# A change to a kernel

A Trainium2 kernel in Tile. Each change is traced through the code before it is run; then its result is given, and at the end why.

## The inputs

From the reference program:

~~~python
D_MODEL = 1024
BATCH = 1
SEQ = 1024
DEPTH = 2
HEAD_DIM = 64
N_GROUPS = 4
GROUP_WIDTH = D_MODEL // N_GROUPS
N_GROUP_HEADS = GROUP_WIDTH // HEAD_DIM
N_IN_SLICES = 13
D_IN = N_IN_SLICES * GROUP_WIDTH
D_FF = 4 * D_MODEL
CONV_WIDTH = 4
RG_LRU_C = 8.0
RET_CHUNK = 128
HGRN_CHUNK = 64
SB_BLOCK = 128
ROPE_BASE = 10000.0
LN_EPS = 1e-5
NORM_EPS = 1e-6
GATE_FLOOR = 1e-30
DEEPNORM_ALPHA = (2 * DEPTH) ** 0.25
DEEPNORM_BETA = (8 * DEPTH) ** -0.25
kernel_name = "hybrid_rglru_retention_stickbreak_hgrn2"
_drawn_inputs = setup_inputs
def setup_inputs(seed: int = 0) -> dict:
    key = jax.random.key(seed)
    ks = jax.random.split(key, 24)
    f32 = jnp.float32
    nrm = lambda k, shape, s: jax.random.normal(k, shape, f32) * s
    lam_u = jax.random.uniform(ks[10], (DEPTH, GROUP_WIDTH), f32, minval=0.9, maxval=0.999)
    lam_p = lam_u ** (1.0 / RG_LRU_C)
    return {
        "x": jax.random.normal(ks[0], (BATCH, SEQ, D_MODEL), f32),
        "ln_in_g": 1.0 + nrm(ks[1], (D_MODEL,), 0.02),
        "ln_in_b": nrm(ks[2], (D_MODEL,), 0.02),
        "w_in": nrm(ks[3], (DEPTH, D_MODEL, D_IN), D_MODEL ** -0.5),
        "conv_w": nrm(ks[4], (DEPTH, CONV_WIDTH, GROUP_WIDTH), CONV_WIDTH ** -0.5),
        "conv_b": nrm(ks[5], (DEPTH, GROUP_WIDTH), 0.02),
        "rg_wa": nrm(ks[6], (DEPTH, N_GROUP_HEADS, HEAD_DIM, HEAD_DIM), HEAD_DIM ** -0.5),
        "rg_ba": nrm(ks[7], (DEPTH, N_GROUP_HEADS, HEAD_DIM), 0.1),
        "rg_wx": nrm(ks[8], (DEPTH, N_GROUP_HEADS, HEAD_DIM, HEAD_DIM), HEAD_DIM ** -0.5),
        "rg_bx": nrm(ks[9], (DEPTH, N_GROUP_HEADS, HEAD_DIM), 0.1),
        "rg_lambda": jnp.log(lam_p) - jnp.log1p(-lam_p),
        "ret_norm_g": 1.0 + nrm(ks[11], (DEPTH, GROUP_WIDTH), 0.02),
        "hgrn_lb_logits": nrm(ks[12], (DEPTH, GROUP_WIDTH), 0.5),
        "hgrn_norm_g": 1.0 + nrm(ks[13], (DEPTH, GROUP_WIDTH), 0.02),
        "w_out": nrm(ks[14], (DEPTH, D_MODEL, D_MODEL), D_MODEL ** -0.5 * DEEPNORM_BETA),
        "ln1_g": 1.0 + nrm(ks[15], (DEPTH, D_MODEL), 0.02),
        "ln1_b": nrm(ks[16], (DEPTH, D_MODEL), 0.02),
        "w_up": nrm(ks[17], (DEPTH, D_MODEL, D_FF), D_MODEL ** -0.5),
        "w_down": nrm(ks[18], (DEPTH, D_FF, D_MODEL), D_FF ** -0.5 * DEEPNORM_BETA),
        "ln2_g": 1.0 + nrm(ks[19], (DEPTH, D_MODEL), 0.02),
        "ln2_b": nrm(ks[20], (DEPTH, D_MODEL), 0.02),
    }
def setup_inputs(seed=0):
    import zlib
    import numpy as np
    out = dict(_drawn_inputs(seed))
    spreads = {}
    factors = {'conv_b': 3.026, 'rg_ba': 8.0, 'rg_bx': 8.0, 'ret_norm_g': 8.0, 'hgrn_norm_g': 8.0}
    for name, (base, spread) in spreads.items():
        noise = np.random.default_rng([zlib.crc32(name.encode()), seed]).standard_normal(out[name].shape)
        drawn = base * np.exp(spread * noise) if base else spread * noise
        out[name] = __import__('jax').numpy.asarray(drawn.astype(out[name].dtype))
    for name, factor in factors.items():
        out[name] = (out[name] * factor).astype(out[name].dtype)
    return out
~~~

## The kernel

This version passes the check below. Parts that the changes do not touch are left out, as marked.

~~~python
from contextlib import ExitStack, nullcontext
import numpy as np
import concourse.bass as bass
import concourse.tile as tile
from concourse import mybir
from concourse._compat import with_exitstack
F32 = mybir.dt.float32
F32R = mybir.dt.float32r
BF16 = mybir.dt.bfloat16
U8 = mybir.dt.uint8
I32 = mybir.dt.int32
AF = mybir.ActivationFunctionType
ALU = mybir.AluOpType
AX = mybir.AxisListType
P = 128
S = 1024
DM = 1024
DEPTH = 2
KT = DM // P
NT = S // P
GW = 256
NH = 4
DH = 64
DFF = 4096
LN_EPS = 1e-5
NORM_EPS = 1e-6
GATE_FLOOR = 1e-30
ALPHA = (2 * DEPTH) ** 0.25
LEVELS = (1, 2, 4, 8, 16, 32)
NRAW, NW, NM, NZ = 2, 4, 13, 13
NPG, NPS, NPT, NPO = 3, 2, 2, 1
(A_X, A_G, R_Q, R_K, R_V, R_G, S_Q, S_K, S_V, D_Q, D_F, D_V, D_G) = range(13)
R_CW, R_CB, R_BA, R_BX, R_LAM, R_RG, R_HG, R_LB, N_ROWS = 0, 16, 20, 24, 28, 32, 36, 40, 44
@with_exitstack
def trunk_kernel(ctx, tc, x, ln_in_g, ln_in_b, w_in, conv_w, conv_b, rg_wa, rg_ba, rg_wx, rg_bx, rg_lambda,
# ... lines 36 to 38 left out
    V, A, T = nc.vector, nc.scalar, nc.tensor
    cpool = ctx.enter_context(tc.tile_pool(name="const", bufs=1))
    big = ctx.enter_context(tc.tile_pool(name="big", bufs=1))
    mid = ctx.enter_context(tc.tile_pool(name="mid", bufs=1))
    sm = ctx.enter_context(tc.tile_pool(name="small", bufs=8))
    pg = ctx.enter_context(tc.tile_pool(name="pg", bufs=NPG, space=bass.MemoryType.PSUM))
    pm = ctx.enter_context(tc.tile_pool(name="pm", bufs=1, space=bass.MemoryType.PSUM))
    dpool = ctx.enter_context(tc.tile_pool(name="spill", bufs=1, space=bass.MemoryType.DRAM))
    AHEAD = 3
    FIRST = ((0, 1), (1, 2), (2, 4), (4, 6), (6, 8))
    PROD = lambda s, n: t_m(s, n)
    def t_act(dt, shape, nm):
        return big.tile(shape, dt, tag="act", name=nm, bufs=8)
    def t_raw(nm):
        return big.tile([P, 1024], F32, tag="wraw", name=nm, bufs=NRAW)
    def t_w(nm):
        return big.tile([P, 1024], F32R, tag="w", name=nm, bufs=2 * NW)
    def t_z(shape, nm, dt=F32):
        return big.tile(shape, dt, tag="z", name=nm, bufs=NZ)
    def t_u(dt, shape, nm):
        return big.tile(shape, dt, tag="u", name=nm, bufs=4)
    def t_m(shape, nm):
        return mid.tile(shape, F32, tag="m", name=nm, bufs=NM)
    def t_s(shape, nm):
        return sm.tile(shape, F32, tag="s", name=nm, bufs=10)
    def p_g():
        return pg.tile([P, 512], F32, tag="g", name="pg")
    def p_s():
        return pm.tile([P, 512], F32, tag="s", name="ps", bufs=NPS)
    def p_t():
        return pm.tile([P, 512], F32, tag="t", name="pt", bufs=NPT)
    def p_o():
        return pm.tile([P, 512], F32, tag="o", name="po", bufs=NPO)
    def weave(*gens):
        gens = list(gens)
        while gens:
            gens = [g for g in gens if next(g, g) is not g]
    def boost():
        return tc.high_priority()
    K = {}
    K["eps"] = cpool.tile([P, 1], F32, name="eps")
    V.memset(K["eps"], LN_EPS)
    A.activation(t_s([P, 1], "warm"), K["eps"], AF.Sqrt)
    def bcast_rows(vec):
        t = t_z([P, DM], "lnp")
        nc.sync.dma_start(out=t, in_=vec.rearrange("(o d) -> o d", o=1).to_broadcast([P, DM]))
        return t
    def rsqrt_small(var, scale, eps, n, nm):
        ve = t_s([P, n], nm + "ve")
        V.tensor_scalar(out=ve, in0=var, scalar1=scale, scalar2=eps, op0=ALU.mult, op1=ALU.add)
        r, t = t_s([P, n], nm + "r"), t_s([P, n], nm + "t")
        V.tensor_scalar(out=r.bitcast(I32), in0=ve.bitcast(I32), scalar1=1, scalar2=None, op0=ALU.logical_shift_right)
        V.tensor_scalar(out=r.bitcast(I32), in0=r.bitcast(I32), scalar1=-1.0, scalar2=float(0x5F3759DF),
                        op0=ALU.mult, op1=ALU.add)
        for _ in range(3):
            V.tensor_tensor(out=t, in0=r, in1=r, op=ALU.mult)
            V.scalar_tensor_tensor(out=t, in0=t, scalar=-0.5, in1=ve, op0=ALU.mult, op1=ALU.mult)
            V.scalar_tensor_tensor(out=r, in0=t, scalar=1.5, in1=r, op0=ALU.add, op1=ALU.mult)
        return r
    def ln_stats(zs):
        n = len(zs)
        st, mv = t_s([P, n, 2, 6], "lnst"), t_s([P, n, 2], "lnmv")
        for i, z in enumerate(zs):
            for j in range(2):
                V.bn_stats(out=st[:, i, j, :], in_=z[:, 512 * j:512 * j + 512])
# ... lines 104 to 106 left out
        A.activation(r, var, AF.Sqrt, bias=K["eps"])
        V.tensor_scalar(out=ve, in0=var, scalar1=LN_EPS, scalar2=-0.5, op0=ALU.add, op1=ALU.mult)
        V.reciprocal(out=r, in_=r)
        V.tensor_tensor(out=t, in0=r, in1=r, op=ALU.mult)
        V.tensor_tensor(out=t, in0=t, in1=ve, op=ALU.mult)
        V.scalar_tensor_tensor(out=r, in0=t, scalar=1.5, in1=r, op0=ALU.add, op1=ALU.mult)
        return mv[:, :, 0], r
    def ln_unit(zs):
        mean, r = ln_stats(zs)
        for i, z in enumerate(zs):
            V.tensor_scalar(out=z, in0=z, scalar1=mean[:, i:i + 1], scalar2=r[:, i:i + 1], op0=ALU.subtract,
                            op1=ALU.mult)
    def ln_full(z, gb, bb, dst, last, eng):
        mean, r = ln_stats([z])
        if last:
            for i in range(2):
                c = slice(512 * i, 512 * i + 512)
                V.scalar_tensor_tensor(out=z[:, c], in0=z[:, c], scalar=mean, in1=gb[:, c], op0=ALU.subtract,
                                       op1=ALU.mult)
                V.scalar_tensor_tensor(out=z[:, c], in0=z[:, c], scalar=r, in1=bb[:, c], op0=ALU.mult, op1=ALU.add)
                nc.sync.dma_start(out=dst[:, c], in_=z[:, c])
        else:
            nb = t_s([P, 1], "lnnb")
            V.scalar_tensor_tensor(out=nb, in0=mean, scalar=-1.0, in1=r, op0=ALU.mult, op1=ALU.mult)
            A.activation(z, z, AF.Identity, scale=r, bias=nb)
            eng.tensor_tensor(out=z, in0=z, in1=gb, op=ALU.mult)
            nc.gpsimd.tensor_tensor(out=z, in0=z, in1=bb, op=ALU.add)
            nc.sync.dma_start(out=dst, in_=z)
    class Act:
        def __init__(self, nm):
            self.hi = [[None] * 2 for _ in range(2)]
            self.lo = [[None] * 2 for _ in range(2)]
            self.nm = nm
        def alloc(self, half, g):
            if self.hi[half][g] is None:
                self.hi[half][g] = t_act(F32R, [P, 4, 512], f"{self.nm}h{half}{g}")
                self.lo[half][g] = t_act(F32R, [P, 4, 512], f"{self.nm}l{half}{g}")
            return self.hi[half][g], self.lo[half][g]
        def get(self, which, kt, half):
            return (self.hi if which == 0 else self.lo)[half][kt // 4][:, kt % 4, :]
    def to_act(act, zs, nt, gcol, bcol):
        half, o, n = nt // 4, (nt % 4) * P, len(zs)
        kn = 4 // n
        for g in range(KT // kn):
            pt = p_t().rearrange("p (k c) -> p k c", k=kn)
            h32 = t_m([P, kn, n * P], "h32")
            for j in range(kn):
                k = kn * g + j
                for i in range(n):
                    T.transpose(pt[:, j, i * P:(i + 1) * P], zs[i][:, k * P:(k + 1) * P], ident)
                if n == 1 and j % 2:
                    V.tensor_scalar(out=h32[:, j, :], in0=pt[:, j, :], scalar1=gcol[:, k:k + 1],
                                    scalar2=bcol[:, k:k + 1], op0=ALU.mult, op1=ALU.add)
                else:
                    A.activation(h32[:, j, :], pt[:, j, :], AF.Identity, scale=gcol[:, k:k + 1], bias=bcol[:, k:k + 1])
            k0 = kn * g
            hi, lo = act.alloc(half, k0 // 4)
            hs, ls = [t[:, k0 % 4:k0 % 4 + kn, o:o + n * P] for t in (hi, lo)]
            A.activation(hs, h32, AF.Copy)
            V.tensor_tensor(out=ls, in0=h32, in1=hs.bitcast(F32), op=ALU.subtract)
    def split_w(raw, nm):
        hi, lo = t_w(nm + "h"), t_w(nm + "l")
        with boost():
            A.activation(hi, raw, AF.Copy)
            V.tensor_tensor(out=lo, in0=raw, in1=hi.bitcast(F32), op=ALU.subtract)
        return hi, lo
    def load_cols(w, cols, nm):
        parts = []
        for g in range(2):
            raw = t_raw(nm)
            rv = raw.rearrange("p (k c) -> p k c", k=4)
            o = 0
            for c0, n in cols:
                nc.sync.dma_start(out=rv[:, :, o:o + n],
                                  in_=w[512 * g:512 * g + 512, c0:c0 + n].rearrange("(k p) c -> p k c", p=P))
                o += n
            hi, lo = [t.rearrange("p (k c) -> p k c", k=4) for t in split_w(raw, nm)]
            parts += [(hi[:, k, :], lo[:, k, :]) for k in range(4)]
        return parts
    def load_rows(w, r0, nm):
        raw = t_raw(nm)
        nc.sync.dma_start(out=raw, in_=w[r0:r0 + P, :])
        return split_w(raw, nm)
    def mm3(ps, pairs):
        n = len(pairs)
        for i, ((ah, al), (bh, bl)) in enumerate(pairs):
            T.matmul(ps, ah, bh, start=(i == 0), stop=False)
            T.matmul(ps, ah, bl, start=False, stop=False)
            T.matmul(ps, al, bh, start=False, stop=(i == n - 1))
    def mm3_on(ps, pairs, first):
        n = len(pairs)
        for i, ((ah, al), (bh, bl)) in enumerate(pairs):
            for j, (a, b) in enumerate(((ah, bh), (ah, bl), (al, bh))):
                T.matmul(ps, a, b, start=(first and i == 0 and j == 0), stop=(i == n - 1 and j == 2),
                         skip_group_check=not first)
    def gemm_cm(w, mt, act, half):
        ps = p_g()
        c = slice(mt * P, mt * P + P)
        mm3(ps, [((w[k][0][:, c], w[k][1][:, c]), (act.get(0, k, half), act.get(1, k, half))) for k in range(KT)])
        return ps
    def gemm_tm(ps, w, act, nt):
        half, t = nt // 4, slice((nt % 4) * P, (nt % 4) * P + P)
        mm3(ps, [((act.get(0, k, half)[:, t], act.get(1, k, half)[:, t]), w[k])
                 for k in range(KT)])
    def gemm_tm_pair(w, act, pr):
        ps = p_g().rearrange("p (t c) -> p t c", t=2)
        for i in range(2):
            gemm_tm(ps[:, i, :], w, act, 2 * pr + i)
        return ps
    def rows_to_cols(col, rows):
        n = rows.shape[0]
        pt = p_t()
        T.transpose(pt[:, :n], rows, ident[:n, :n])
        A.activation(col, pt[:, :n], AF.Copy)
    def load_ln_params(nm, g, b, eng):
        g, b = [ap.rearrange("(r p) -> r p", p=P) if len(ap.shape) == 1 else ap.rearrange("l (k p) -> (l k) p", p=P)
                for ap in (g, b)]
        n = g.shape[0]
        rows = t_m([2 * n, P], "lnrow")
        for i, ap in enumerate((g, b)):
            eng.dma_start(out=rows[n * i:n * i + n, :], in_=ap)
        col = cpool.tile([P, 2 * n], F32, name=nm)
        rows_to_cols(col, rows)
        return col[:, :n], col[:, n:]
    def load_params():
        rows = t_m([N_ROWS, P], "prow")
        for r0, ap in ((R_CW, conv_w.rearrange("l w (k p) -> (l w k) p", p=P)),
                       (R_CB, conv_b.rearrange("l (k p) -> (l k) p", p=P)),
                       (R_BA, rg_ba.rearrange("l (k h) j -> (l k) (h j)", h=2)),
                       (R_BX, rg_bx.rearrange("l (k h) j -> (l k) (h j)", h=2)),
                       (R_LAM, rg_lambda.rearrange("l (k p) -> (l k) p", p=P)),
                       (R_RG, ret_norm_g.rearrange("l (k p) -> (l k) p", p=P)),
# ... lines 239 to 241 left out
        col = cpool.tile([P, N_ROWS], F32, name="pcol")
        rows_to_cols(col, rows)
        lam = col[:, R_LAM:R_LAM + 4]
        cf = cpool.tile([P, 2, 4], F32, name="cf")
        e = t_s([P, 4], "e")
        A.activation(e, lam, AF.Abs)
        A.activation(e, e, AF.Exp, scale=-1.0)
        V.tensor_scalar(out=e, in0=e, scalar1=1.0, scalar2=None, op0=ALU.add)
        A.activation(e, e, AF.Ln)
        V.scalar_tensor_tensor(out=e, in0=lam, scalar=0.0, in1=e, op0=ALU.min, op1=ALU.subtract)
        V.tensor_scalar(out=cf[:, 0, :], in0=e, scalar1=8.0, scalar2=0.0, op0=ALU.mult, op1=ALU.min)
        V.tensor_scalar(out=cf[:, 1, :], in0=cf[:, 0, :], scalar1=-1.0, scalar2=None, op0=ALU.mult)
        lg = col[:, R_LB:R_LB + 4].rearrange("p (l k) -> p l k", l=2)
        mx = t_s([P, 2], "mx")
        V.tensor_tensor(out=mx, in0=lg[:, 0, :], in1=lg[:, 1, :], op=ALU.max)
# ... lines 257 to 261 left out
        V.tensor_tensor(out=sme, in0=ex[:, 0, :], in1=ex[:, 1, :], op=ALU.add)
        V.reciprocal(out=sme, in_=sme)
        for l in range(2):
            V.tensor_tensor(out=ex[:, l, :], in0=ex[:, l, :], in1=sme, op=ALU.mult)
        lb = cpool.tile([P, 2, 2, 2], F32, name="lb")
        V.tensor_tensor(out=lb[:, 0, 0, :], in0=ex[:, 0, :], in1=ex[:, 0, :], op=ALU.subtract)
        V.tensor_tensor(out=lb[:, 0, 1, :], in0=ex[:, 0, :], in1=ex[:, 1, :], op=ALU.add)
        V.tensor_tensor(out=lb[:, 0, 1, :], in0=lb[:, 0, 1, :], in1=ex[:, 0, :], op=ALU.subtract)
        V.tensor_scalar(out=lb[:, 1], in0=lb[:, 0], scalar1=-1.0, scalar2=1.0, op0=ALU.mult, op1=ALU.add)
        return col, cf, lb
    def seg(s, kt=None):
        return [(s * GW, GW)] if kt is None else [(s * GW + kt * P, P)]
    def proj_d(l, act, vt, gt):
        def spread(dst, ps, pr, fn):
            pv = ps.rearrange("p t (hp h e) -> p t hp h e", hp=2, h=2)
            c0 = 4 * (pr % 2)
            dv = dst[pr // 2][:, c0:c0 + 4].rearrange("p (t par) hp e -> p t par hp e", par=2)
            for par in range(2):
                for h in range(2):
                    fn(dv[DH * h:DH * h + DH, :, par], pv[DH * par:DH * par + DH, :, :, h, :])
        def silu(d, s_):
            A.activation(d, s_, AF.Sigmoid)
            V.tensor_tensor(out=d, in0=s_, in1=d, op=ALU.mult)
# ... lines 285 to 293 left out
    def mixer_d(l, act, vt, gt):
# ... lines 295 to 312 left out
        def unit(hp, half, q, k, f, state):
# ... lines 314 to 317 left out
            def pairs():
                for c in range(8):
                    for h in range(2):
                        yield c, hr[h], slice(c * DH, (c + 1) * DH)
            def scores():
                ps = p_s().rearrange("p (c t) -> p c t", c=8)
                for c, r, cs in pairs():
                    T.matmul(ps[r, c, :], k[r, cs], q[r, cs], start=True, stop=True)
                return ps
            def sums(prod, n):
                ps = p_s()[:, :n]
                T.matmul(ps, K["ones"], prod[:, :n], start=True, stop=True)
                return ps
# ... lines 331 to 393 left out
            if half == 0:
                V.memset(st[:, 0, :], 0.0)
                s_out = sm.tile([P, DH], F32, tag="dso", name="dso", bufs=2)
# ... lines 397 to 436 left out
    def mixer_c(l, act):
        vt = t_u(F32, [P, 8, 256], "cv")
        def proj_v():
            w = load_cols(w_in[l], seg(S_V), "wc")
            for pr in range(4):
                A.activation(vt[:, 2 * pr:2 * pr + 2, :], gemm_tm_pair(w, act, pr), AF.Copy)
# ... lines 443 to 463 left out
        def block(hp, nb, q, k, po):
            L = (nb + 1) * P
# ... lines 466 to 505 left out
        def pair(hp, q, k):
            for half in range(2):
                po = p_o()
                for nb in range(4 * half, 4 * half + 4):
                    block(hp, nb, q, k, po)
                A.activation(y[:, hp, half * 512:half * 512 + 512], po, AF.Copy)
        q0, k0 = proj_qk(0)
# ... lines 513 to 520 left out
    def proj_b(l, act, which, dst):
        for s in which:
            i = (s - R_Q) % 2
            w = load_cols(w_in[l], seg(s), "wb")
            for pr in range(4):
                ps = gemm_tm_pair(w, act, pr)
                d = dst[pr][:, i]
                if s == R_G:
                    A.activation(d, ps, AF.Sigmoid)
                    V.tensor_tensor(out=d, in0=ps, in1=d, op=ALU.mult)
                else:
                    A.activation(d, ps, AF.Copy)
# ... lines 533 to 545 left out
    def mixer_b(l, qk, vg, y):
        st = sm.tile([P, 2, P], F32, tag="bst", name="bst", bufs=1)
# ... lines 548 to 609 left out
    def proj_a(l, act):
        xs, gs = [], []
        for kt in range(2):
            w = load_cols(w_in[l], seg(A_X, kt) + seg(A_G, kt), "wa")
            xa, g = t_z([P, S], "axa"), t_z([P, S], "ag")
            for half in range(2):
                hs = slice(512 * half, 512 * half + 512)
                A.activation(xa[:, hs], gemm_cm(w, 0, act, half), AF.Copy)
                A.activation(g[:, hs], gemm_cm(w, 1, act, half), AF.Gelu_apprx_tanh)
            xs.append(xa), gs.append(g)
        return xs, gs
    def mixer_a(l, xs, gs, y):
# ... lines 622 to 629 left out
        def pc(row, kt):
            return col[:, row + 2 * l + kt:row + 2 * l + kt + 1]
        def unit(kt, half):
# ... lines 633 to 635 left out
            def cw(w):
                return col[:, R_CW + 8 * l + 2 * w + kt:R_CW + 8 * l + 2 * w + kt + 1]
# ... lines 638 to 662 left out
            if half == 0:
                hs[kt] = sm.tile([P, 1], F32, tag="ahs", name="ahs", bufs=2)
# ... lines 665 to 669 left out
    def cload(nm, ap, dt=F32):
        K[nm] = cpool.tile(list(ap.shape), dt, name=nm)
        if dt == F32:
            nc.scalar.dma_start(out=K[nm], in_=ap)
        else:
            t = t_m(list(ap.shape), "c32")
            nc.scalar.dma_start(out=t, in_=ap)
            V.tensor_copy(K[nm], t)
    spill = dpool.tile([NT, P, DM], F32, name="spill")
    resid = dpool.tile([NT, P, DM], F32, name="resid")
    def residual_rows(g, b):
        r = bcast_rows(g), bcast_rows(b)
        for t in r:
            V.tensor_scalar(out=t, in0=t, scalar1=ALPHA, scalar2=None, op0=ALU.mult)
        return r
    def residual(z, gb, bb):
        V.tensor_tensor(out=z, in0=z, in1=gb, op=ALU.mult)
        V.tensor_tensor(out=z, in0=z, in1=bb, op=ALU.add)
    def residual_spilled(g, b):
        r = t_u(F32, [P, 2, DM], "rgb")
        for i, v in enumerate((g, b)):
            nc.gpsimd.dma_start(out=r[:, i], in_=v.rearrange("(o d) -> o d", o=1).to_broadcast([P, DM]))
        V.tensor_scalar(out=r, in0=r, scalar1=ALPHA, scalar2=None, op0=ALU.mult)
        for nt in range(NT):
            for j in range(2):
                c = slice(512 * j, 512 * j + 512)
                t = t_m([P, 512], "rs")
                nc.gpsimd.dma_start(out=t, in_=spill[nt][:, c])
                residual(t, r[:, 0, c], r[:, 1, c])
                nc.gpsimd.dma_start(out=resid[nt][:, c], in_=t)
    act = Act("x0")
    zs = [t_z([P, DM], "z") for _ in range(NT)]
    def load_x(nt):
        nc.sync.dma_start(out=zs[nt], in_=x[0, nt * P:(nt + 1) * P, :])
    ident = cpool.tile([P, P], F32, name="ident")
# ... lines 705 to 709 left out
    first = proj_d(0, act, vt, gt)
    next(first)
    for nt in range(2, NT):
# ... lines 713 to 722 left out
    ln1 = load_ln_params("lnc1", ln1_g, ln1_b, nc.gpsimd)
    ln2 = load_ln_params("lnc2", ln2_g, ln2_b, nc.gpsimd)
    res_g, res_b = ln_in_g, ln_in_b
    K["col"], K["cf"], K["lb"] = load_params()
    cload("diag", c_diag)
    K["ones"] = cpool.tile([P, P], F32, name="ones")
# ... lines 729 to 736 left out
    K["zero"] = cpool.tile([P, 1], F32, name="zero")
    V.memset(K["zero"], 0.0)
    for l in range(DEPTH):
# ... lines 740 to 745 left out
        ys[2] = mixer_c(l, act)
        qk = [t_z([P, 2, 2, 256], f"bqk{i}") for i in range(4)]
        proj_b(l, act, (R_Q, R_K), qk)
        rotary(qk)
        vg = [t_z([P, 2, 2, 256], f"bvg{i}") for i in range(4)]
        proj_b(l, act, (R_V,), vg)
        xs, gs = proj_a(l, act)
        ys[0] = t_u(F32, [P, 2, S], "ya")
        with boost():
            mixer_a(l, xs, gs, ys[0])
        proj_b(l, act, (R_G,), vg)
        ya = Act("y")
        def split_y(g, t0, n):
            half, o = t0 // 512, t0 % 512
            hi, lo = ya.alloc(half, g // 2)
            ks = slice(2 * (g % 2), 2 * (g % 2) + 2)
            src = ys[g][:, :, t0:t0 + n]
            A.activation(hi[:, ks, o:o + n], src, AF.Copy)
            V.tensor_tensor(out=lo[:, ks, o:o + n], in0=src, in1=hi[:, ks, o:o + n].bitcast(F32), op=ALU.subtract)
        for half in range(2):
            for g in (3, 2, 0):
                split_y(g, 512 * half, 512)
        ys[1] = t_u(F32, [P, 2, S], "yb")
        with boost():
            for pr, _ in enumerate(mixer_b(l, qk, vg, ys[1])):
                split_y(1, 256 * pr, 256)
        if dbg is not None and l == dbg[0]:
            for g in range(4):
                nc.sync.dma_start(out=dbg[1][g], in_=ys[g])
        zs = []
        for nt in range(NT):
            z = t_z([P, DM], "z")
            nc.sync.dma_start(out=z, in_=resid[nt])
            zs.append(z)
        gb, bb = residual_rows(ln1_g[l], ln1_b[l])
        act = Act("m")
        for cqs in ((0, 1), (2,), (3,)):
            ws = [load_cols(w_out[l], [(cq * 256, 256)], "wo") for cq in cqs]
            for nt in range(NT):
                for i, cq in enumerate(cqs):
                    ps = p_g()[:, :256]
                    gemm_tm(ps, ws[i], ya, nt)
                    zc = zs[nt][:, cq * 256:cq * 256 + 256]
                    V.tensor_tensor(out=zc, in0=zc, in1=ps, op=ALU.add)
                if cqs[-1] == 3 and nt % 2:
                    ln_unit(zs[nt - 1:nt + 1])
                    to_act(act, zs[nt - 1:nt + 1], nt - 1, *[c[:, 8 * l:8 * l + 8] for c in ln1])
        for z in zs:
            residual(z, gb, bb)
        nxt = Act("x") if l + 1 < DEPTH else None
        NCH = DFF // 512
        def up_chunk(c, sink):
            wu = [None, None]
            for i, half in ((0, 0), (1, 0), (0, 1), (1, 1)) if c == 0 else ((0, 0), (0, 1), (1, 0), (1, 1)):
                if wu[i] is None:
                    wu[i] = load_cols(w_up[l], [(c * 512 + i * 256, 256)], "wu")
                for f in range(2):
                    sink(i, half, f, gemm_cm(wu[i], f, act, half))
        def chunk_fast(c):
            base = [[[None] * 2 for _ in range(2)] for _ in range(2)]
            def sink(i, half, f, ps):
                r, u = t_m([P, 512], "mr"), t_m([P, 512], "mu")
                A.activation(r, ps, AF.Relu)
                V.tensor_tensor(out=u, in0=ps, in1=r, op=ALU.mult)
                base[half][i][f] = u
            up_chunk(c, sink)
            raw = [[None] * 2 for _ in range(2)]
            def load_b(j, k):
                raw[j][k] = t_z([P, 2, 512], f"wd{j}{k}")
                r0 = c * 512 + 256 * j
                nc.sync.dma_start(out=raw[j][k], in_=w_down[l][r0:r0 + 256, 512 * k:512 * k + 512].rearrange(
                    "(f p) d -> p f d", p=P))
            for jk in ((0, 0), (1, 0), (0, 1), (1, 1)):
                load_b(*jk)
            (a11, a12), (a21, a22) = base
            (b11, b12), (b21, b22) = raw
            def op_a(src):
                t = t_u(F32R, [P, 2, 2, 512], "sa")
                for f in range(2):
                    A.activation(t[:, 0, f], src[f], AF.Copy)
                    V.tensor_tensor(out=t[:, 1, f], in0=src[f], in1=t[:, 0, f].bitcast(F32), op=ALU.subtract)
                return t
            def op_b(src):
                hi, lo = split_w(src.rearrange("p f d -> p (f d)"), "wd")
                return [t.rearrange("p (f d) -> p f d", f=2) for t in (hi, lo)]
            def sub(out, x, y):
                V.tensor_tensor(out=out, in0=x, in1=y, op=ALU.subtract)
            def product(a, b, bank, first, *sums):
                for i in range(4):
                    t = slice(i * P, i * P + P)
                    ps = bank(i)
                    mm3_on(ps, [((a[:, 0, f, t], a[:, 1, f, t]), (b[0][:, f, :], b[1][:, f, :])) for f in range(2)], first)
                    for th, d in sums:
                        zc = zs[4 * th + i][:, 512 * d:512 * d + 512]
                        V.tensor_tensor(out=zc, in0=zc, in1=ps, op=ALU.add)
            x = [p_s(), p_s(), p_t(), p_t()]
            fresh = lambda i: p_g()
            product(op_a(a11), op_b(b11), lambda i: x[i], True, (0, 0))
            product(op_a(a12), op_b(b21), fresh, True, (0, 0))
            s1 = t_z([P, 2, 512], "s1")
            for f in range(2):
                V.tensor_tensor(out=s1[:, f], in0=a21[f], in1=a22[f], op=ALU.add)
            sv = [s1[:, 0], s1[:, 1]]
            sub(b11, b12, b11)
            product(op_a(sv), op_b(b11), fresh, True, (1, 1), (0, 1))
            for f in range(2):
                sub(sv[f], sv[f], a11[f])
            sub(b11, b22, b11)
            product(op_a(sv), op_b(b11), lambda i: x[i], False, (0, 1))
            for f in range(2):
                sub(a21[f], a11[f], a21[f])
            sub(b12, b22, b12)
            product(op_a(a21), op_b(b12), lambda i: x[i], False, (1, 1))
            sub(b21, b21, b11)
            product(op_a(a22), op_b(b21), lambda i: x[i], False, (1, 0))
            for f in range(2):
                sub(a12[f], a12[f], sv[f])
            product(op_a(a12), op_b(b22), fresh, True, (0, 1))
        def chunk_last(c):
            us = [(t_u(F32R, [P, 2, S], "uh"), t_u(F32R, [P, 2, S], "ul")) for _ in range(2)]
            def sink(i, half, f, ps):
                ru = t_z([P, 2, 512], "mru")
                r, u = ru[:, 0], ru[:, 1]
                A.activation(r, ps, AF.Relu)
                V.tensor_tensor(out=u, in0=ps, in1=r, op=ALU.mult)
                s = slice(half * 512, half * 512 + 512)
                uh, ul = us[i]
                A.activation(uh[:, f, s], u, AF.Copy)
                V.tensor_tensor(out=ul[:, f, s], in0=u, in1=uh[:, f, s].bitcast(F32), op=ALU.subtract)
            up_chunk(c, sink)
            if nxt is None:
                gb, bb = bcast_rows(ln2_g[l]), bcast_rows(ln2_b[l])
            ws = [load_rows(w_down[l], c * 512 + i * P, "wd") for i in range(4)]
            for nt in range(NT):
                t = slice(nt * P, nt * P + P)
                for n in range(2):
                    ps = p_g()
                    o = slice(n * 512, n * 512 + 512)
                    mm3(ps, [((us[i][0][:, f, t], us[i][1][:, f, t]), (ws[2 * i + f][0][:, o], ws[2 * i + f][1][:, o]))
                             for i in range(2) for f in range(2)])
                    zc = zs[nt][:, o]
                    with boost() if nxt is None and nt == NT - 1 else nullcontext():
                        V.tensor_tensor(out=zc, in0=zc, in1=ps, op=ALU.add)
                if nxt is None:
                    with boost() if nt == NT - 1 else nullcontext():
                        ln_full(zs[nt], gb, bb, out[0, nt * P:(nt + 1) * P, :], nt == NT - 1,
                                nc.gpsimd if nt % 2 else V)
                elif nt % 2:
                    zp = zs[nt - 1:nt + 1]
                    ln_unit(zp)
                    to_act(nxt, zp, nt - 1, *[c[:, 8 * l:8 * l + 8] for c in ln2])
                    for i in range(2):
                        nc.sync.dma_start(out=spill[nt - 1 + i], in_=zp[i])
        for c in range(NCH - 1):
            chunk_fast(c)
        chunk_last(NCH - 1)
        act = nxt
        res_g, res_b = ln2_g[l], ln2_b[l]
def constants():
    f32 = np.float32
    ident = np.eye(P, dtype=f32)
    neg = np.where(np.arange(P)[None, :] < np.arange(P)[:, None], 0.0, -1e30).astype(f32)
    i = np.arange(DH)
    lm = np.zeros((P, len(LEVELS), DH), f32)
    for n, m in enumerate(LEVELS):
        kb, qb = i[:, None] // m, i[None, :] // m
        lm[:, n, :] = np.tile((qb % 2 == 1) & (kb == qb - 1), (2, 1))
    lm[:, 0, :32] = np.tile(i[:, None] == 2 * i[None, :32], (2, 1))
    lm[:, 1, :] = np.tile((i[:, None, None, None] == 4 * i[None, None, :16, None] + i[None, :2, None, None])
                          & (i[None, None, None, :2] >= 0), (2, 1, 1, 1)).reshape(P, DH)
    diag = np.tile(np.eye(DH, dtype=f32), (2, 1))
    lg = np.log1p(-np.exp2(-5.0 - np.arange(NH))).astype(f32).astype(np.float64)
    pos = np.arange(P, dtype=np.float64)
    dec = np.where(pos[:, None, None] <= pos[None, None, :], np.exp(-P * lg)[None, :, None], 0.0).astype(f32)
    dec = np.ascontiguousarray(dec.reshape(P, 2, 2, P).transpose(0, 2, 1, 3))
    gam = np.exp(P * lg).astype(f32)
    gcol = np.zeros((P, 2), f32)
    for h in range(NH):
        gcol[DH * (h % 2):DH * (h % 2) + DH, h // 2] = gam[h]
    inv = np.power(10000.0, -np.arange(0, DH, 2) / DH).astype(f32)
    ang = (np.arange(S, dtype=f32)[:, None] * inv[None, :]).astype(f32).astype(np.float64)
    cs = np.stack([np.cos(ang), np.sin(ang)])
    qd, kd = np.exp(lg[None, :] * (pos[:, None] + 1)), np.exp(lg[None, :] * (P - 1 - pos[:, None])) / 8.0
    rot = np.zeros((4, 2, P, 2, 2, NH, 32), f32)
    for pr in range(4):
        for t in range(2):
            c = cs[:, (2 * pr + t) * P:(2 * pr + t + 1) * P, :]
            for w, d in enumerate((qd, kd)):
                rot[pr, w, :, :, t] = np.einsum("ypd,ph->pyhd", c, d)
    rot = rot.reshape(4, 2, P, 2, 8, 32)
    return dict(c_ident=ident, c_neg16=neg, c_lmask=lm, c_diag=diag,
                c_decay=dec, c_rot=rot, c_gam=gcol)
_INS = ['x', 'ln_in_g', 'ln_in_b', 'w_in', 'conv_w', 'conv_b', 'rg_wa', 'rg_ba', 'rg_wx', 'rg_bx', 'rg_lambda',
        'ret_norm_g', 'hgrn_lb_logits', 'hgrn_norm_g', 'w_out', 'ln1_g', 'ln1_b', 'w_up', 'w_down', 'ln2_g', 'ln2_b']
_OUTS = [((1, S, DM), 'float32')]
TCARGS = dict(schedule_with_timeline_sim=True)
def kernel(**inputs):
    import concourse.bacc as _bacc
    from concourse.bass_utils import run_bass_kernel_spmd as _run
    nc = _bacc.Bacc("TRN2", target_bir_lowering=False, num_devices=1, dynamic_dma_scratch_size=1024)
    arrays, args = {}, []
    given = {name: np.ascontiguousarray(inputs[name]) for name in _INS}
    given.update(constants())
    for name, a in given.items():
        arrays[f"in_{name}_dram"] = a
        args.append(nc.dram_tensor(f"in_{name}_dram", a.shape, mybir.dt.from_np(a.dtype), kind="ExternalInput").ap())
    for i, (shape, dtype) in enumerate(_OUTS):
        dt = mybir.dt.from_np(np.dtype(dtype))
        args.append(nc.dram_tensor(f"out_{i}_dram", shape, dt, kind="ExternalOutput").ap())
# ... lines 955 to 959 left out
~~~

## The check

Each version is built for the chip and then run in the instruction-level simulator with its race detector on. The run must end, and the outputs must be finite and agree with the reference within bounds. A version can fail by a data race, a semaphore race, a deadlock, NaN or inf, wrong values, a read of memory that it has not written, or a refusal by the build. The simulator fills memory that was never written with NaN and refuses most reads of bytes that still belong to an earlier tile. Tile gives a tile its slot at its first write; tiles of one tag take their slots in the order in which the code first writes them, while other ready work may be reordered; a deadlock over slots is found when the kernel is built.

## Change 1, to the kernel above

~~~diff
--- before.py
+++ after.py
@@ -144,14 +144,18 @@
             return self.hi[half][g], self.lo[half][g]
         def get(self, which, kt, half):
             return (self.hi if which == 0 else self.lo)[half][kt // 4][:, kt % 4, :]
-    def to_act(act, zs, nt, gcol, bcol):
+    def to_act(act, zs, nt, gcol, bcol, keep=None):
         half, o, n = nt // 4, (nt % 4) * P, len(zs)
         kn = 4 // n
         for g in range(KT // kn):
             pt = p_t().rearrange("p (k c) -> p k c", k=kn)
-            h32 = t_m([P, kn, n * P], "h32")
+            k0 = kn * g
+            if keep is None:
+                h32 = t_m([P, kn, n * P], "h32")
+            else:
+                h32 = keep[half][k0 // 4][:, k0 % 4:k0 % 4 + kn, o:o + n * P]
             for j in range(kn):
-                k = kn * g + j
+                k = k0 + j
                 for i in range(n):
                     T.transpose(pt[:, j, i * P:(i + 1) * P], zs[i][:, k * P:(k + 1) * P], ident)
                 if n == 1 and j % 2:
@@ -159,7 +163,6 @@
                                     scalar2=bcol[:, k:k + 1], op0=ALU.mult, op1=ALU.add)
                 else:
                     A.activation(h32[:, j, :], pt[:, j, :], AF.Identity, scale=gcol[:, k:k + 1], bias=bcol[:, k:k + 1])
-            k0 = kn * g
             hi, lo = act.alloc(half, k0 // 4)
             hs, ls = [t[:, k0 % 4:k0 % 4 + kn, o:o + n * P] for t in (hi, lo)]
             A.activation(hs, h32, AF.Copy)
@@ -779,6 +782,7 @@
             zs.append(z)
         gb, bb = residual_rows(ln1_g[l], ln1_b[l])
         act = Act("m")
+        keep = [[t_u(F32, [P, 4, 512], f"f{h}{g}") for g in range(2)] for h in range(2)]
         for cqs in ((0, 1), (2,), (3,)):
             ws = [load_cols(w_out[l], [(cq * 256, 256)], "wo") for cq in cqs]
             for nt in range(NT):
@@ -789,93 +793,220 @@
                     V.tensor_tensor(out=zc, in0=zc, in1=ps, op=ALU.add)
                 if cqs[-1] == 3 and nt % 2:
                     ln_unit(zs[nt - 1:nt + 1])
-                    to_act(act, zs[nt - 1:nt + 1], nt - 1, *[c[:, 8 * l:8 * l + 8] for c in ln1])
-        for z in zs:
-            residual(z, gb, bb)
+                    to_act(act, zs[nt - 1:nt + 1], nt - 1, *[c[:, 8 * l:8 * l + 8] for c in ln1], keep)
         nxt = Act("x") if l + 1 < DEPTH else None
         NCH = DFF // 512
-        def up_chunk(c, sink):
+        def t_base(i, j):
+            return big.tile([P, 2, 512], F32, tag="w", name=f"u{i}{j}", bufs=2 * NW)
+        def square(t):
+            A.activation(t, t, AF.Relu)
+            A.activation(t, t, AF.Square)
+        def sub(out, x, y):
+            V.tensor_tensor(out=out, in0=x, in1=y, op=ALU.subtract)
+        def add(out, x, y):
+            V.tensor_tensor(out=out, in0=x, in1=y, op=ALU.add)
+        def run(steps):
+            steps[0][0]()
+            for i, (_, work) in enumerate(steps):
+                if i + 1 < len(steps):
+                    steps[i + 1][0]()
+                work()
+        def up_plain(c):
+            base = [[t_base(i, j) for j in range(2)] for i in range(2)]
             wu = [None, None]
-            for i, half in ((0, 0), (1, 0), (0, 1), (1, 1)) if c == 0 else ((0, 0), (0, 1), (1, 0), (1, 1)):
-                if wu[i] is None:
-                    wu[i] = load_cols(w_up[l], [(c * 512 + i * 256, 256)], "wu")
+            for j, half in ((0, 0), (1, 0), (0, 1), (1, 1)):
+                if wu[j] is None:
+                    wu[j] = load_cols(w_up[l], [(c * 512 + j * 256, 256)], "wu")
                 for f in range(2):
-                    sink(i, half, f, gemm_cm(wu[i], f, act, half))
-        def chunk_fast(c):
-            base = [[[None] * 2 for _ in range(2)] for _ in range(2)]
-            def sink(i, half, f, ps):
-                r, u = t_m([P, 512], "mr"), t_m([P, 512], "mu")
-                A.activation(r, ps, AF.Relu)
-                V.tensor_tensor(out=u, in0=ps, in1=r, op=ALU.mult)
-                base[half][i][f] = u
-            up_chunk(c, sink)
-            raw = [[None] * 2 for _ in range(2)]
-            def load_b(j, k):
-                raw[j][k] = t_z([P, 2, 512], f"wd{j}{k}")
+                    u = base[half][j][:, f]
+                    A.activation(u, gemm_cm(wu[j], f, act, half), AF.Relu)
+                    A.activation(u, u, AF.Square)
+            return base
+        sd = [[dpool.tile([P, 4, 512], F32R, name=f"sd{l}{i}{p}") for p in range(2)] for i in range(4)]
+        def sums_of_input():
+            (f11, f12), (f21, f22) = keep
+            for j in range(2):
+                v11, v12, v21, v22 = [t[:, 2 * j:2 * j + 2, :] for t in (f11, f12, f21, f22)]
+                def put(i, src):
+                    hi, lo = [t_z([P, 2, 512], f"sx{p}", F32R) for p in range(2)]
+                    A.activation(hi, src, AF.Copy)
+                    sub(lo, src, hi.bitcast(F32))
+                    for p, t in enumerate((hi, lo)):
+                        nc.gpsimd.dma_start(out=sd[i][p][:, 2 * j:2 * j + 2, :], in_=t)
+                add(v22, v21, v22)
+                put(0, v22)
+                sub(v22, v22, v11)
+                put(1, v22)
+                sub(v21, v11, v21)
+                put(2, v21)
+                sub(v12, v12, v22)
+                put(3, v12)
+        def fetch(i, alloc):
+            ts = [alloc(F32R, [P, 4, 512], f"s{i}{p}") for p in range(2)]
+            for p in range(2):
+                nc.gpsimd.dma_start(out=ts[p], in_=sd[i][p])
+            return ts
+        def act_pair(half, g):
+            return [act.hi[half][g], act.lo[half][g]]
+        def up_steps(c, fixed, moving, done):
+            base = [[None] * 2 for _ in range(2)]
+            x, y, z_ = [p_g(), p_g()], [p_t(), p_t()], []
+            b, op = {}, {}
+            def load(j, k):
+                t = t_raw(f"wu{j}{k}").rearrange("p (k c) -> p k c", k=4) if j == 0 else t_z([P, 4, 256], f"wu{j}{k}")
+                r0, c0 = 512 * j, c * 512 + 256 * k
+                nc.sync.dma_start(out=t, in_=w_up[l][r0:r0 + 512, c0:c0 + 256].rearrange("(k p) c -> p k c", p=P))
+                b[j, k] = t
+            def split(t):
+                hi, lo = split_w(t.rearrange("p k c -> p (k c)"), "wu")
+                op["w"] = [v.rearrange("p (k c) -> p k c", k=4) for v in (hi, lo)]
+            def prods(w, xs, banks, first):
+                for f in range(2):
+                    fs = slice(f * P, f * P + P)
+                    mm3_on(banks[f], [((w[0][:, k, fs], w[1][:, k, fs]), (xs[0][:, k, :], xs[1][:, k, :]))
+                                      for k in range(4)], first)
+            def ev(fn):
+                for f in range(2):
+                    fn(f)
+            def step(prep, xs, banks, first, after):
+                w = []
+                def p_():
+                    prep()
+                    w.append(op["w"])
+                def r_():
+                    prods(w[0], xs(), banks(), first)
+                    after()
+                return p_, r_
+            def t_new(i, j):
+                base[i][j] = t_base(i, j)
+                return base[i][j]
+            def p1():
+                for jk in ((0, 0), (0, 1), (1, 1), (1, 0)):
+                    load(*jk)
+                split(b[0, 0])
+            def p5():
+                sub(b[0, 0], b[0, 1], b[0, 0])
+                split(b[0, 0])
+            def p6():
+                sub(b[0, 0], b[1, 1], b[0, 0])
+                split(b[0, 0])
+            def p7():
+                sub(b[0, 1], b[1, 1], b[0, 1])
+                split(b[0, 1])
+            def p4():
+                sub(b[1, 0], b[1, 0], b[0, 0])
+                split(b[1, 0])
+            def a1():
+                t = t_new(0, 0)
+                ev(lambda f: A.activation(t[:, f], x[f], AF.Copy))
+            def a5():
+                t = t_new(1, 1)
+                ev(lambda f: A.activation(t[:, f], y[f], AF.Copy))
+                moving[0] = fetch(3, t_act)
+            def a6():
+                t = t_new(0, 1)
+                ev(lambda f: A.activation(t[:, f], x[f], AF.Copy))
+            def sum_square(i, j, banks):
+                t = base[i][j]
+                ev(lambda f: add(t[:, f], t[:, f], banks[f]))
+                square(t)
+                done(i, j)
+            def a3():
+                if c + 1 < NCH:
+                    moving[0] = fetch(0, t_act)
+                sum_square(0, 1, y)
+            def a4():
+                t = t_new(1, 0)
+                ev(lambda f: A.activation(t[:, f], x[f], AF.Relu))
+                A.activation(t, t, AF.Square)
+                done(1, 0)
+            def zb():
+                z_.extend((p_g(), p_o()))
+                return z_
+            return base, [
+                step(p1, lambda: act_pair(0, 0), lambda: x, True, a1),
+                step(p5, lambda: moving[0], lambda: y, True, a5),
+                step(p6, lambda: fixed[0], lambda: x, False, a6),
+                step(lambda: split(b[1, 0]), lambda: act_pair(0, 1), zb, True, lambda: sum_square(0, 0, z_)),
+                step(p7, lambda: fixed[1], lambda: x, False, lambda: sum_square(1, 1, x)),
+                step(lambda: split(b[1, 1]), lambda: moving[0], lambda: y, False, a3),
+                step(p4, lambda: act_pair(1, 1), lambda: x, False, a4)]
+        def down_steps(c, base):
+            b, op, s_ = {}, {}, []
+            x = []
+            def load(j, k):
+                t = t_raw(f"wd{j}{k}").rearrange("p (f d) -> p f d", f=2) if j == 0 else t_z([P, 2, 512], f"wd{j}{k}")
                 r0 = c * 512 + 256 * j
-                nc.sync.dma_start(out=raw[j][k], in_=w_down[l][r0:r0 + 256, 512 * k:512 * k + 512].rearrange(
-                    "(f p) d -> p f d", p=P))
-            for jk in ((0, 0), (1, 0), (0, 1), (1, 1)):
-                load_b(*jk)
-            (a11, a12), (a21, a22) = base
-            (b11, b12), (b21, b22) = raw
-            def op_a(src):
-                t = t_u(F32R, [P, 2, 2, 512], "sa")
+                nc.sync.dma_start(out=t, in_=w_down[l][r0:r0 + 256, 512 * k:512 * k + 512].rearrange("(f p) d -> p f d", p=P))
+                b[j, k] = t
+            def prep(a, w):
+                av = []
                 for f in range(2):
-                    A.activation(t[:, 0, f], src[f], AF.Copy)
-                    V.tensor_tensor(out=t[:, 1, f], in0=src[f], in1=t[:, 0, f].bitcast(F32), op=ALU.subtract)
-                return t
-            def op_b(src):
-                hi, lo = split_w(src.rearrange("p f d -> p (f d)"), "wd")
-                return [t.rearrange("p (f d) -> p f d", f=2) for t in (hi, lo)]
-            def sub(out, x, y):
-                V.tensor_tensor(out=out, in0=x, in1=y, op=ALU.subtract)
-            def product(a, b, bank, first, *sums):
-                for i in range(4):
-                    t = slice(i * P, i * P + P)
-                    ps = bank(i)
-                    mm3_on(ps, [((a[:, 0, f, t], a[:, 1, f, t]), (b[0][:, f, :], b[1][:, f, :])) for f in range(2)], first)
-                    for th, d in sums:
-                        zc = zs[4 * th + i][:, 512 * d:512 * d + 512]
-                        V.tensor_tensor(out=zc, in0=zc, in1=ps, op=ALU.add)
-            x = [p_s(), p_s(), p_t(), p_t()]
-            fresh = lambda i: p_g()
-            product(op_a(a11), op_b(b11), lambda i: x[i], True, (0, 0))
-            product(op_a(a12), op_b(b21), fresh, True, (0, 0))
-            s1 = t_z([P, 2, 512], "s1")
-            for f in range(2):
-                V.tensor_tensor(out=s1[:, f], in0=a21[f], in1=a22[f], op=ALU.add)
-            sv = [s1[:, 0], s1[:, 1]]
-            sub(b11, b12, b11)
-            product(op_a(sv), op_b(b11), fresh, True, (1, 1), (0, 1))
-            for f in range(2):
-                sub(sv[f], sv[f], a11[f])
-            sub(b11, b22, b11)
-            product(op_a(sv), op_b(b11), lambda i: x[i], False, (0, 1))
-            for f in range(2):
-                sub(a21[f], a11[f], a21[f])
-            sub(b12, b22, b12)
-            product(op_a(a21), op_b(b12), lambda i: x[i], False, (1, 1))
-            sub(b21, b21, b11)
-            product(op_a(a22), op_b(b21), lambda i: x[i], False, (1, 0))
-            for f in range(2):
-                sub(a12[f], a12[f], sv[f])
-            product(op_a(a12), op_b(b22), fresh, True, (0, 1))
-        def chunk_last(c):
-            us = [(t_u(F32R, [P, 2, S], "uh"), t_u(F32R, [P, 2, S], "ul")) for _ in range(2)]
-            def sink(i, half, f, ps):
-                ru = t_z([P, 2, 512], "mru")
-                r, u = ru[:, 0], ru[:, 1]
-                A.activation(r, ps, AF.Relu)
-                V.tensor_tensor(out=u, in0=ps, in1=r, op=ALU.mult)
-                s = slice(half * 512, half * 512 + 512)
-                uh, ul = us[i]
-                A.activation(uh[:, f, s], u, AF.Copy)
-                V.tensor_tensor(out=ul[:, f, s], in0=u, in1=uh[:, f, s].bitcast(F32), op=ALU.subtract)
-            up_chunk(c, sink)
+                    hi, lo = [mid.tile([P, 512], F32R, tag="m", name=f"sa{p}", bufs=NM) for p in range(2)]
+                    A.activation(hi, a[:, f], AF.Copy)
+                    sub(lo, a[:, f], hi.bitcast(F32))
+                    av.append((hi, lo))
+                hi, lo = split_w(w.rearrange("p f d -> p (f d)"), "wd")
+                op["a"], op["w"] = av, [v.rearrange("p (f d) -> p f d", f=2) for v in (hi, lo)]
+            def step(pre, operands, bank, first, *sums):
+                got = []
+                def p_():
+                    pre()
+                    prep(*operands())
+                    got.append((op["a"], op["w"]))
+                def r_():
+                    a, w = got[0]
+                    if not x:
+                        x.extend((p_s(), p_s(), p_t(), p_t()))
+                    for i in range(4):
+                        t = slice(i * P, i * P + P)
+                        ps = x[i] if bank == "x" else p_g()
+                        mm3_on(ps, [((a[f][0][:, t], a[f][1][:, t]), (w[0][:, f, :], w[1][:, f, :])) for f in range(2)], first)
+                        for th, d in sums:
+                            zc = zs[4 * th + i][:, 512 * d:512 * d + 512]
+                            add(zc, zc, ps)
+                return p_, r_
+            def loads():
+                for jk in ((0, 0), (1, 0), (0, 1), (1, 1)):
+                    load(*jk)
+            def p5():
+                s_.append(t_z([P, 2, 512], "s1"))
+                add(s_[0], base[1][0], base[1][1])
+                sub(b[0, 0], b[0, 1], b[0, 0])
+            def p6():
+                sub(s_[0], s_[0], base[0][0])
+                sub(b[0, 0], b[1, 1], b[0, 0])
+            def p3():
+                sub(base[0][1], base[0][1], s_[0])
+            def p7():
+                sub(base[1][0], base[0][0], base[1][0])
+                sub(b[0, 1], b[1, 1], b[0, 1])
+            def p4():
+                sub(b[1, 0], b[1, 0], b[0, 0])
+            nop = lambda: None
+            return [
+                step(loads, lambda: (base[0][0], b[0, 0]), "x", True, (0, 0)),
+                step(nop, lambda: (base[0][1], b[1, 0]), "f", True, (0, 0)),
+                step(p5, lambda: (s_[0], b[0, 0]), "f", True, (1, 1), (0, 1)),
+                step(p6, lambda: (s_[0], b[0, 0]), "x", False, (0, 1)),
+                step(p3, lambda: (base[0][1], b[1, 1]), "f", True, (0, 1)),
+                step(p7, lambda: (base[1][0], b[0, 1]), "x", False, (1, 1)),
+                step(p4, lambda: (base[1][1], b[1, 0]), "x", False, (1, 0))]
+        def last_down(c, us):
             if nxt is None:
                 gb, bb = bcast_rows(ln2_g[l]), bcast_rows(ln2_b[l])
-            ws = [load_rows(w_down[l], c * 512 + i * P, "wd") for i in range(4)]
+            ws = []
+            for i in range(4):
+                r0 = c * 512 + i * P
+                if i == 2:
+                    raw = t_raw("wd")
+                    nc.sync.dma_start(out=raw, in_=w_down[l][r0:r0 + P, :])
+                    hi, lo = [t_z([P, 1024], f"wd{p}", F32R) for p in range(2)]
+                    A.activation(hi, raw, AF.Copy)
+                    sub(lo, raw, hi.bitcast(F32))
+                    ws.append((hi, lo))
+                else:
+                    ws.append(load_rows(w_down[l], r0, "wd"))
             for nt in range(NT):
                 t = slice(nt * P, nt * P + P)
                 for n in range(2):
@@ -896,9 +1027,29 @@
                     to_act(nxt, zp, nt - 1, *[c[:, 8 * l:8 * l + 8] for c in ln2])
                     for i in range(2):
                         nc.sync.dma_start(out=spill[nt - 1 + i], in_=zp[i])
-        for c in range(NCH - 1):
-            chunk_fast(c)
-        chunk_last(NCH - 1)
+        base = up_plain(0)
+        sums_of_input()
+        for z in zs:
+            residual(z, gb, bb)
+        moving = [None]
+        fixed = [fetch(1, t_u), fetch(2, t_u)]
+        moving[0] = fetch(0, t_act)
+        steps = down_steps(0, base)
+        for c in range(1, NCH - 1):
+            base, up = up_steps(c, fixed, moving, lambda i, j: None)
+            steps += up + down_steps(c, base)
+        us = []
+        def done(i, j):
+            if not us:
+                us.extend([(t_u(F32R, [P, 2, S], "uh"), t_u(F32R, [P, 2, S], "ul")) for _ in range(2)])
+            t, cols = base_last[i][j], slice(i * 512, i * 512 + 512)
+            for f in range(2):
+                hi, lo = us[j][0][:, f, cols], us[j][1][:, f, cols]
+                A.activation(hi, t[:, f], AF.Copy)
+                sub(lo, t[:, f], hi.bitcast(F32))
+        base_last, up = up_steps(NCH - 1, fixed, moving, done)
+        run(steps + up)
+        last_down(NCH - 1, us)
         act = nxt
         res_g, res_b = ln2_g[l], ln2_b[l]
 def constants():
~~~

### Trace

1. Hunks, in order.
 - `to_act` gains `keep`; with it `h32` is a slice of a `u` tile instead of an `m` tile.
 - `keep`: four `t_u` tiles `[P, 4, 512]`, tag `u` (4 slots of 8 KiB).
 - `residual` moves behind `up_plain(0)` and `sums_of_input()`.
 - `t_base`: tag `w`, 4 KiB, `bufs=2 * NW`, shared with `t_w`.
 - `up_plain`: chunk 0's up projection; `load_cols` (tags `wraw`, `w`), `p_g` banks, four `t_base` tiles.
 - `sd`: eight DRAM tiles per layer; `sums_of_input` fills them through `z` tiles; `fetch` reads them into `u` or `act`.
 - `up_steps`, `down_steps`, `run`: seven-product steps, each prepared one step ahead; banks `g`, `t`, `o`, `s`.
 - `last_down`: the third weight pair goes to `z` instead of `w`.
 - Driver: `fixed`, `moving`, `done`, `us`.

2. `to_act` with `keep`. For nt-1 = 0, n = 2, kn = 2, g = 0..3, k0 is 0, 2, 4, 6. The slice `keep[half][k0 // 4][:, k0 % 4:k0 % 4 + kn, o:o + n * P]` is [P, 2, 256], the shape of `h32` before. The last call, nt-1 = 6, gives half 1, o = 256. All four tiles are fully covered. Their slots come from the four `ys` tiles, last read by `split_y`. Closed.

3. Up algebra. With A as token half by K half, `sums_of_input` puts S1 = A21+A22, S2 = S1-A11, S3 = A11-A21, S4 = A12-S2. Steps: x = A11·B11 (copied to base00); y = S1(B12-B11) (base11); x += S2·T2 with T2 = B22-B12+B11 (base01); z = A12·B21, added to base00; x += S3(B22-B12), added to base11; y += S4·B22, added to base01; x += A22(B21-T2), which is C21. These are the four correct blocks. `down_steps` keeps the seven products of the old `chunk_fast`. Values are right.

4. Is the `act` tag overfull? Act "m" holds all 8 slots. `act_pair(1, 0)` is never asked for after `up_plain(0)`, so its two tiles free up for `fetch(0, t_act)`. `fetch(3, t_act)` follows the last read of S1, and `fetch(0, t_act)` in `a3` follows the last read of S4. Eight fit.

5. The `u` tag in the last chunk. `fixed` holds 4. S2 is last read at step 3, and `done(0, 0)` at step 4 first writes `us[0]` (2 slots). S3 is last read at step 5, and `done(1, 1)` then writes `us[1]`. This fits exactly.

6. `z` in `sums_of_input`: eight `zs` plus `gb`, `bb` is 10 of 13. Each `put` needs two, released by its DMAs. The DMAs `nc.gpsimd.dma_start(out=sd[i][p]...` have a float32r destination; the Trainium skill counts that as a cast, allowed only from GpSimd, which is the issuer. Closed.

7. PSUM in the step machine: up uses 2 `g` + 2 `t`, then z takes 1 `g` + 1 `o`, so 3 of 3 `g` banks. Down uses 2 `s` + 2 `t` plus rotating `g`. Each tile fills a bank, so one group's start does not clear another's bits. Fits.

8. `w` in the step machine: two operand pairs in flight (4) plus up to four base tiles is 8. At step 7's work: operands of up 7 and down 1, base00, base11, base01, then base10, exactly 8. The next pair waits for up 7's matmuls, already issued. No cycle there.

9. `w` in `up_plain(0)`. Slots: `NRAW, NW, NM, NZ = 2, 4, 13, 13`, so `2 * NW` = 8. `load_cols` loops `for g in range(2)` and each `split_w` takes `hi, lo`, hence 4 `w` tiles per call. The loop is `for j, half in ((0, 0), (1, 0), (0, 1), (1, 1))`.
 - Trip (0,0): `wu[0]` takes 4. `A.activation(u, gemm_cm(wu[j], f, act, half), AF.Relu)` first writes base[0][0]: 5.
 - Trip (1,0): `wu[1]` needs 4 more. The first three, hi and lo of g = 0 and hi of g = 1, make 8. The lo of g = 1 is the ninth.
 
 Does anything free a slot before it?

10. Candidates for release. The earlier `wo` tiles can all be gone, which gives the full 8 and no more. base[0][0] lives on: `down_steps(0, base)` reads it later, and the second down step's prep and beyond come after `up_plain`. Every tile of `wu[0]` is read again in trip (0,1), by both f = 0 and f = 1. So a slot opens only if trip (0,1) finishes its f = 1 matmuls before trip (1,0) finishes.

11. Could reordering achieve that? `gemm_cm` takes `p_g()`, `NPG` = 3 banks. First writes in tag `g` follow code order: (1,0)f0, (1,0)f1, (0,1)f0, (0,1)f1. The first two groups may start on k = 0..3, but k = 4..7 need `al` of g = 1, the ninth tile, so neither completes and both banks stay held. (0,1)f0 may take the third bank and finish, yet its evacuation writes base[1][0], a `w` tile that comes after the ninth in the tag's order and has no slot either. Its bank stays held, so (0,1)f1 has no bank. `wu[0]` is never fully read and no slot is released. The cycle is closed: lo of `wu[1]` waits for `wu[0]`, which waits for a `g` bank, which waits for lo of `wu[1]`.

12. Cross-check against the old kernel. Its chunk 0 used the same two-loads-first order, but `base` came from `t_m`, tag `m` with 13 slots, so `w` held exactly 8. Moving the base tiles into `w` without changing that order produces the ninth. Letting the boosted splits run earlier does not help: tiles of tag `w` take their slots in the order in which the code first writes them, so the splits of `wu[1]` still come after base[0][0], and the lo of g = 1 is still the ninth.

13. `last_down`: three pairs in `w` (6) beside the final base tiles, with the third pair in `z`; nothing there is reached before step 11's stall. Unseen parts of the mixers lie before it and release their `w` tiles independently.

14. Weighing: algebra, `act`, `u`, `z` and PSUM close. A build refusal for the float32r DRAM tiles remains only slightly possible, and no line supports one. The slot cycle in `up_plain(0)` occurs on every schedule, in layer 0, and should be found while the build allocates slots. The forecast is a deadlock.

Verdict before the run: it deadlocks (chance of passing: 4 in 100).

### Result

The version deadlocked.

~~~text
DeadlockException: Deadlock detected!
Tile wd01_6708 (needed by I-6709, InstDMACopy from kernel.py::940) is waiting for a slot of tag 'wraw' of pool 'big' (bufs=2); all of that tag's slots are held by wd00_6704, wu_6424.
Tile wul_6427 (needed by I-6429, InstTensorTensor from kernel.py::174) is waiting for a slot of tag 'w' of pool 'big' (bufs=8); all of that tag's slots are held by u00_6348, wuh_6354, wuh_6360, wuh_6420, wuh_6426, wul_6355, wul_6361, wul_6421.
Tile pg_6511 (needed by I-6512, InstMatmult from kernel.py::196) is waiting for a slot of tag 'g' of pool 'pg' (bufs=3); all of that tag's slots are held by pg_6430, pg_6457, pg_6484.
Tile s00_6672 (needed by I-6674, InstDMACopy from kernel.py::847) is waiting for a slot of tag 'act' of pool 'big' (bufs=8); all of that tag's slots are held by mh00_5982, mh01_6002, mh10_6200, mh11_6220, ml00_5983, ml01_6003, ml10_6201, ml11_6221.
If the tiles on a line above must be live at the same time, raise bufs= for their tag or give some of them another tag.
  line 1106, in kernel: with tile.TileContext(nc, **TCARGS) as tc:
~~~

## Trying a fix

Steps 9 to 11 found it: `wul_6427` is the ninth `w` tile, behind `u00_6348` and seven `wu` tiles; the three `pg` holders are step 11's stalled banks. The `wraw` and `act` lines follow from it. Both halves must finish with `wu[0]` before `wu[1]` loads.

~~~diff
--- before.py
+++ after.py
@@ -815,5 +815,5 @@
             base = [[t_base(i, j) for j in range(2)] for i in range(2)]
             wu = [None, None]
-            for j, half in ((0, 0), (1, 0), (0, 1), (1, 1)):
+            for j, half in ((0, 0), (0, 1), (1, 0), (1, 1)):
                 if wu[j] is None:
                     wu[j] = load_cols(w_up[l], [(c * 512 + j * 256, 256)], "wu")
~~~

In code order `w` now holds four weights plus two base tiles, 6; `wu[0]` is then dead, so `wu[1]` gives 6 again and the last two bases make 8 of 8. Each base still receives its own token half and column half. Later, `w` peaks at 8, `z` stays within 13, `u` and `act` within their slots. The remaining risk is numerical error in the added seven-product up projection, or the float32r transfers, neither yet run; a pass is likely. Chance of passing: 82 in 100.

The patched version passed the check.

The run confirms that the new order removes the slot cycle and that the rest of the change meets the check; the patched version was not run on a chip. The patch cures the fault. It gives up the chance to compute half 0 with `wu[1]` before half 1.

The cause says "before `wu[1]` loads". That is too strong: its first `w` tiles may be written earlier, and the transfers fill `wraw`. The slot for the last of its four must not depend on a read that itself waits for that tile.

## Why change 1 failed

Tile releases a slot only after the last use of its tile, and tiles of one tag take slots in the code's order of first writes. A tile therefore cannot wait for a reader that itself waits for that tile. The message and the printed `bufs` show that this order does so. Before the change the same trip order was safe, because the squared results came from `t_m` and left `w` to the weight splits.

On a chip. The build stops while the instructions are being ordered, so no program exists and nothing reaches a chip.

The trace in hindsight. The forecast before the first run was right, and steps 9 to 11 decided it. Step 2's claim about which tiles held the `u` slots rests partly on left-out mixer lines.

The patched version keeps the `sd` tiles, so its pass answers the doubt in step 14: the build accepts the float32r DRAM tiles. It also keeps `t_base` in tag `w`, so step 8's count of exactly 8 applies to it; the run shows that eight slots are enough, not that all eight are needed.

To carry over. When a change moves results into the tag of the operands that produce them, count that tag's live tiles at each loop trip in code order, including a second operand load made before the first operand's last read, and check whether that last read waits, here through held PSUM banks, for a tile that still lacks a slot.
